# A change to a kernel

A Trainium2 kernel in Tile. Each change is traced through the code before it is run; then its result is given, and at the end why.

## The inputs

From the reference program:

~~~python
D_MODEL = 1024
BATCH = 1
SEQ = 512
DEPTH = 1
PLE_DIM = 256
RMS_EPS = 1e-6
ROPE_THETA = 10000.0
RET_HEADS = 8
RET_DK = D_MODEL // RET_HEADS
RET_DV = 2 * RET_DK
RET_CHUNK = 128
RET_QK_W = RET_HEADS * RET_DK
RET_V_W = RET_HEADS * RET_DV
NSA_HEADS = 16
NSA_GROUPS = 2
NSA_HPG = NSA_HEADS // NSA_GROUPS
NSA_DH = 64
NSA_Q_W = NSA_HEADS * NSA_DH
NSA_KV_W = NSA_GROUPS * NSA_DH
NSA_GATE_W = 3 * NSA_HEADS
CMP_LEN = 32
CMP_STRIDE = 16
CMP_HIDDEN = 256
SEL_BLOCK = 64
SEL_TOPN = 8
WINDOW = 512
NSA_QBLOCK = 64
FORCE_SCORE = 1e6
NEG_INF = -1e30
MLP_HIDDEN = 4 * D_MODEL
IN_SPLITS = [RET_QK_W, RET_QK_W, RET_V_W, RET_V_W, NSA_Q_W] + [NSA_KV_W] * 6 + [NSA_GATE_W]
D_IN = sum(IN_SPLITS)
kernel_name = "hybrid_retention_nsa_gated_block"
_drawn_inputs = setup_inputs
def setup_inputs(seed: int = 0) -> dict:
    key = jax.random.key(seed)
    ks = jax.random.split(key, 24)
    nrm = lambda k, shape, fan_in: jax.random.normal(k, shape, jnp.float32) * (fan_in ** -0.5)
    gain = lambda k, shape: 1.0 + 0.02 * jax.random.normal(k, shape, jnp.float32)
    L = DEPTH
    offs = jax.random.randint(ks[2], (BATCH, 1), 0, 1024, dtype=jnp.int32)
    return {
        "x": jax.random.normal(ks[0], (BATCH, SEQ, D_MODEL), jnp.float32),
        "p": jax.random.normal(ks[1], (DEPTH, BATCH, SEQ, PLE_DIM), jnp.float32),
        "positions": offs + jnp.arange(SEQ, dtype=jnp.int32)[None, :],
        "norm_mix_g": gain(ks[3], (L, D_MODEL)),
        "w_in": nrm(ks[4], (L, D_MODEL, D_IN), D_MODEL),
        "ret_gn_g": gain(ks[5], (L, RET_V_W)),
        "w_ret_o": nrm(ks[6], (L, RET_V_W, D_MODEL), RET_V_W),
        "cmp_pe_k": 0.1 * jax.random.normal(ks[7], (L, CMP_LEN, NSA_DH), jnp.float32),
        "cmp_k_w1": nrm(ks[8], (L, CMP_LEN * NSA_DH, CMP_HIDDEN), CMP_LEN * NSA_DH),
        "cmp_k_w2": nrm(ks[9], (L, CMP_HIDDEN, NSA_DH), CMP_HIDDEN),
        "cmp_pe_v": 0.1 * jax.random.normal(ks[10], (L, CMP_LEN, NSA_DH), jnp.float32),
        "cmp_v_w1": nrm(ks[11], (L, CMP_LEN * NSA_DH, CMP_HIDDEN), CMP_LEN * NSA_DH),
        "cmp_v_w2": nrm(ks[12], (L, CMP_HIDDEN, NSA_DH), CMP_HIDDEN),
        "w_nsa_o": nrm(ks[13], (L, NSA_Q_W, D_MODEL), NSA_Q_W),
        "w_merge_gate": nrm(ks[14], (L, D_MODEL, 2 * D_MODEL), D_MODEL),
        "w_out": nrm(ks[15], (L, D_MODEL, D_MODEL), D_MODEL),
        "norm_mlp_g": gain(ks[16], (L, D_MODEL)),
        "w_mlp_up": nrm(ks[17], (L, D_MODEL, MLP_HIDDEN), D_MODEL),
        "w_mlp_down": nrm(ks[18], (L, MLP_HIDDEN, D_MODEL), MLP_HIDDEN),
        "norm_ple_g": gain(ks[19], (L, D_MODEL)),
        "w_ple_gate": nrm(ks[20], (L, D_MODEL, D_MODEL), D_MODEL),
        "w_ple_proj": nrm(ks[21], (L, PLE_DIM, D_MODEL), PLE_DIM),
        "norm_final_g": gain(ks[22], (D_MODEL,)),
    }
def setup_inputs(seed=0):
    import zlib
    import numpy as np
    out = dict(_drawn_inputs(seed))
    spreads = {}
    factors = {'norm_mix_g': 4.362,
     'ret_gn_g': 8.0,
     'cmp_pe_k': 22.559,
     'cmp_pe_v': 30.16,
     'norm_mlp_g': 12.611,
     'norm_ple_g': 200.0,
     'norm_final_g': 22.487,
     'w_ple_gate': 21.688,
     'p': 8.0,
     'w_ple_proj': 8.0}
    for name, (base, spread) in spreads.items():
        noise = np.random.default_rng([zlib.crc32(name.encode()), seed]).standard_normal(out[name].shape)
        drawn = base * np.exp(spread * noise) if base else spread * noise
        out[name] = __import__('jax').numpy.asarray(drawn.astype(out[name].dtype))
    for name, factor in factors.items():
        out[name] = (out[name] * factor).astype(out[name].dtype)
    return out
~~~

## The kernel

This version passes the check below. Parts that the changes do not touch are left out, as marked.

~~~python
from contextlib import ExitStack
import numpy as np
import concourse.bass as bass
import concourse.tile as tile
from concourse import mybir
F32 = mybir.dt.float32
F32R = mybir.dt.float32r
I32 = mybir.dt.int32
AF = mybir.ActivationFunctionType
ALU = mybir.AluOpType
AX = mybir.AxisListType
PSUM = bass.MemoryType.PSUM
P = 128
S = 512
D = 1024
KT = D // P
NH = 8
NQ = 4
EPS = 1e-6
NEG = -1e30
GELU_C = 0.7978845608028654
MAGIC = 1.5 * 2.0**23
MAGIC_HI = 1.5 * 2.0**33
TWO_PI_1 = 6.28125
TWO_PI_2 = 0.00193500518798828125
TWO_PI_3 = 6.283185307179586 - TWO_PI_1 - TWO_PI_2
HALF_SHUFFLE = [(j + 16) % 32 for j in range(32)]
C_ID, C_CADD, C_C01 = 0, 128, 256
C_INVR, C_SGNR, C_INVN, C_SGNN = 288, 289, 291, 292
C_COLS = 294
G_MIX, G_MLP, G_PLE, G_GN = 0, 8, 16, 24
class Piece:
    def __init__(self, src, n=1024, width=512, keep=None):
        self.src, self.n, self.width = src, n, width
        self.keep = keep
        self.raw, self.hi, self.lo = None, {}, {}
    def parts(self, c0=0, c1=None):
        return [(self, i) for i in range(c0 // self.width, -(-(c1 or self.n) // self.width))] if self.width else [(self, 0)]
    def cols(self, c0, c1):
        i = c0 // self.width
        c = slice(c0 - i * self.width, c1 - i * self.width)
        return self.hi[i][:, c], self.lo[i][:, c]
class Item:
# ... lines 44 to 50 stand in the diff
    a, b = list(a), list(b)
    while a or b:
        if not b or (a and ca / ta <= cb / tb):
            ca += a[0].cost
            out.append(a.pop(0))
        else:
            cb += b[0].cost
            out.append(b.pop(0))
    return out
class Op:
    def __init__(self, eng, cost, fn, deps=(), prio=0.0, take=(), give=()):
        self.eng, self.cost, self.fn, self.deps, self.prio = eng, cost, fn, [d for d in deps if d], prio
        self.take, self.give = tuple(take), tuple(give)
        self.end = None
def arrange(ops, rings):
    lag = {"pe": 0.2, "act": 0.15, "dve": 0.15, "pool": 0.15, "dma": 0.0}
    free = dict.fromkeys(lag, 0.0)
    ring = {tag: [] for tag in rings}
    slot, out = {}, []
    ops = list(ops)
    while ops:
        best = None
        for i, op in enumerate(ops):
            t, ok = free[op.eng], True
            for d in op.deps:
                if d.end is None:
                    ok = False
                    break
                t = max(t, d.end + (lag[d.eng] if d.eng != op.eng else 0.06))
            if not ok:
                continue
            for tag in op.take:
                k = len(ring[tag]) - rings[tag]
                if k >= 0:
                    if ring[tag][k] is None:
                        ok = False
                        break
                    t = max(t, ring[tag][k])
            if ok and (best is None or (t, op.prio) < best[:2]):
                best = t, op.prio, i
        t, _, i = best
        op = ops.pop(i)
        op.end = free[op.eng] = t + op.cost
        for tag in op.take:
            slot[tag, op] = len(ring[tag])
            ring[tag].append(None)
        for tag, taker in op.give:
            ring[tag][slot[tag, taker]] = op.end + lag[op.eng]
        out.append(op)
    return out
def layer_kernel(tc: tile.TileContext, a: dict, out: bass.AP):
    with ExitStack() as ctx:
        _layer_kernel(ctx, tc, a, out)
def _layer_kernel(ctx, tc, a, out):
    nc = tc.nc
    pe, act, dve, pool, sp = nc.tensor, nc.scalar, nc.vector, nc.gpsimd, nc.sync
    ctx.enter_context(tc.manual_schedule())
    open_pools = {}
    P_ = {}
    def open_(name, **kw):
        g = tc.tile_pool(name=name, reuse_waits="tile", **kw)
        P_[name] = g.__enter__()
        open_pools[name] = g
        return P_[name]
    def close(*names):
        for n in names:
            open_pools.pop(n).__exit__(None, None, None)
    const = open_("const", bufs=1)
    wp = open_("wp", bufs=2)
    sm = open_("sm", bufs=2)
    dram = open_("dram", bufs=1, space=bass.MemoryType.DRAM)
    psp = open_("psp", bufs=1, space=PSUM)
    def bank(tag, shape=(P, S)):
        return psp.tile(list(shape), F32, tag=tag, name="ps_" + tag, bufs={"s": 2, "t": 2}.get(tag, 1))
    psp.tile([P, 2 * S], F32, tag="s", name="ps_s", bufs=2)
    order, pieces_ = [], []
# ... lines 127 to 133 stand in the diff
            sp.dma_start(p.raw, p.src)
    def split(n, low=True, eng=dve):
# ... lines 136 to 142 stand in the diff
        if not p.width:
            return
        c = slice(i * p.width, min((i + 1) * p.width, p.n))
        if i not in p.hi:
            p.hi[i] = part_tile(p, i, c, "hi")
            act.activation(p.hi[i], p.raw[:, c], AF.Copy)
# ... lines 149 to 155 stand in the diff
        while issued[0] < len(pieces_) and (issued[0] < 3 or pieces_[issued[0] - 3] in done):
            issue(pieces_[issued[0]])
    def defer(fn):
        deferred.append(fn)
    def run(items):
        for it in items:
            order.extend(it.parts)
        for p, _ in order:
            if p not in pieces_:
                pieces_.append(p)
        n = 0
        for it in items:
            for _ in it.parts:
                if not it.apart:
                    split(n)
                n += 1
            if it.pe:
                it.pe()
            for p, _ in it.parts:
# ... lines 175 to 182 stand in the diff
                for fn in [deferred.pop(0) for _ in range(len(deferred))]:
                    fn()
            if it.post:
                it.post()
    def mm3(ps, sh, sl, mh, ml, first, last):
        pe.matmul(ps, sh, mh, start=first, stop=False)
        pe.matmul(ps, sh, ml, start=False, stop=False)
        pe.matmul(ps, sl, mh, start=False, stop=last)
    def dense(tag, pieces, xs, post, nsub=2, off=0):
        st = {}
        get, nk = xs
        mats = [(pieces[(k + off) // 8], (k + off) % 8 * P, k) for k in range(nk)]
        its, seen = [], set()
        for part in np.array_split(np.arange(nk), nsub):
            mine = [mats[i] for i in part]
            new = []
            for p, c, _ in mine:
                for q in p.parts(c, c + P):
                    if q not in seen:
                        seen.add(q)
                        new.append(q)
            def go(mine=mine):
                if "ps" not in st:
                    st["ps"] = bank(tag)
                x = get()
                for p, c, k in mine:
                    mm3(st["ps"], *p.cols(c, c + P), *x[k], k == 0, k == nk - 1)
            fin = (lambda: post(st["ps"])) if part[-1] == nk - 1 else None
            its.append(Item(0.65 * len(mine), go, fin, new))
        return its
    def rsqrt(v, n, tag, eng=dve):
        yi = sm.tile([P, n], I32, tag=tag + "y", name="rs_y")
        q = sm.tile([P, n], F32, tag=tag + "q", name="rs_q")
        r = sm.tile([P, n], F32, tag=tag + "r", name="rs_r")
        y = yi.bitcast(F32)
        dve.tensor_scalar(yi, v.bitcast(I32), -0.5, float(0x5F3759DF), op0=ALU.mult, op1=ALU.add)
        def then(o, x, c, op, z):
            if eng is pool:
                eng.tensor_single_scalar(x, x, c, op=op)
                eng.tensor_tensor(o, x, z, op=ALU.mult)
            else:
                eng.scalar_tensor_tensor(o, x, c, z, op0=op, op1=ALU.mult)
        eng.tensor_tensor(q, y, y, op=ALU.mult)
        eng.tensor_tensor(q, q, v, op=ALU.mult)
        eng.tensor_scalar(r, q, 0.375, -1.25, op0=ALU.mult, op1=ALU.add)
        eng.tensor_tensor(r, r, q, op=ALU.mult)
        then(y, r, 1.875, ALU.add, y)
        eng.tensor_tensor(q, y, y, op=ALU.mult)
        then(q, q, -0.5, ALU.mult, v)
        then(y, q, 1.5, ALU.add, y)
        return y
    def parts(pool_, t, tag, name, late=False, **kw):
        hi = pool_.tile(list(t.shape), F32R, tag=tag + "h", name=name + "h", **kw)
        lo = pool_.tile(list(t.shape), F32R, tag=tag + "l", name=name + "l", **kw)
        act.activation(hi, t, AF.Copy)
        low = lambda: dve.tensor_tensor(lo, t, hi.bitcast(F32), op=ALU.subtract)
        if late:
            defer(low)
        else:
            low()
        return hi, lo
    T = {"blk": {}}
    cst = const.tile([P, C_COLS], F32, name="cst")
    gains = const.tile([P, 40], F32, name="gains")
    ident = cst[:, C_ID : C_ID + P]
    ident_r = const.tile([P, P], F32R, name="ident_r")
    mask_r = const.tile([P, 256], F32R, name="mask_r")
    ones = const.tile([P, 2], F32, name="ones")
    half_pi = const.tile([P, 1], F32, name="half_pi")
    gate = const.tile([P, NQ, 48], F32, name="gate")
    pp_dram = dram.tile([P, NQ, D], F32, name="pp_dram")
    def token_rstd(accs, tag):
        def sums():
            ps = bank("t")
# ... lines 257 to 260 left out
        def after():
            v = sm.tile([P, NQ], F32, tag=tag + "v", name="v")
            dve.tensor_scalar(v, T["ss"][:, 0 : 2 * NQ].rearrange("p (t o) -> p t o", o=2)[:, :, 0], 1.0 / D, EPS, op0=ALU.mult, op1=ALU.add)
            T[tag] = rsqrt(v, NQ, tag)
        return Item(0.3, sums, after)
    def over_partitions(tag, dst):
        def go():
            T["bc"] = bank("t")
            for t in range(NQ):
                pe.matmul(T["bc"][:, t * P : (t + 1) * P], T[tag][:, t : t + 1].broadcast_to([P, P]), ident, start=True, stop=True)
        return Item(0.9, go, lambda: act.activation(dst(), T["bc"], AF.Copy))
    items = []
    add = items.append
    def table(pool_, name, ci, cs, tmp):
# ... lines 275 to 289 left out
        def ends():
            ang, kk, _, _ = T[name]
# ... lines 292 to 300 left out
    def load_positions(t):
        for i in range(2):
            sp.dma_start(t[64 * i : 64 * i + 64], a["positions"][:, i * (S // 2) : (i + 1) * (S // 2)].broadcast_to([64, S // 2]))
# ... lines 304 to 308 left out
    w_pp = [Piece(a["w_ple_proj"][i]) for i in range(2)]
    NV = 304
    w_nv = [Piece(a["w_nvg"][:, 3 * c : min(3 * c + 3, KT), :].rearrange("p k n -> p (k n)"), NV * min(3, KT - 3 * c), NV) for c in range(3)]
    def start():
# ... lines 313 to 329 left out
        for k in range(2):
            sp.dma_start(pT[:, k, :], a["pT"][:, k, :])
            if k == 0:
                issue(w_pp[0])
        for k in range(0, KT, 2):
            sp.dma_start(xT[:, k : k + 2, :], a["xT"][:, k : k + 2, :])
        issue(w_pp[1])
        sp.dma_start(cst, a["consts"])
        sp.dma_start(gains, a["gains"])
# ... lines 339 to 342 left out
        T["p"] = [parts(ap, pT[:, k, :], f"p{k}", "p") for k in range(2)]
# ... lines 344 to 359 left out
    for nh in range(2):
        for t in range(NQ):
            def go(nh=nh, t=t):
                w = w_pp[nh]
                T["pp"] = bank(("d", "v")[t % 2])
# ... lines 365 to 367 left out
            def post(nh=nh, t=t):
                sb = P_["a0"].tile([P, S], F32, tag="pps", name="pp_sb", bufs=8)
                if nh == 0 and t % 2:
# ... lines 371 to 373 left out
                sp.dma_start(pp_dram[:, t, nh * S : (nh + 1) * S], sb)
                if nh == 0 and t < 3:
                    square_x(2 * t)
                    square_x(2 * t + 1)
            early = {(0, 0): w_pp[0].parts(), (0, 2): w_pp[1].parts(), (1, 1): [(w_nv[0], 0), (w_nv[0], 1)]}
            add(Item(1.3, go, post, early.get((nh, t), ()), 0))
            if (nh, t) == (1, 0):
# ... lines 381 to 413 left out
    for k in range(KT):
        add(Item(0, None, lambda k=k: make_h(k + 2) if k + 2 <= KT else None))
        def go(k=k):
            if k == 0:
                T["nv"] = [bank(x, (P, NV)) for x in ("d", "v", "s", "s")]
# ... lines 419 to 422 left out
        add(Item(1.5, go, post_nv if k == KT - 1 else None, w_nv[k // 3].parts(k % 3 * NV, (k % 3 + 1) * NV) if k > 1 else (), 2))
    def cmp_start():
# ... lines 425 to 428 left out
        sp.dma_start(T["pes"], a["cmp_pe"])
        sp.dma_start(T["w2"], a["cmp_w2"])
        T["mask"] = n1.tile([P, 256], F32, tag="gl1", name="mask")
        sp.dma_start(T["mask"], a["mask"])
# ... lines 433 to 458 left out
    def post_key(br):
        def post(ps):
            t1 = rope_nsa(ps, 0.125)
            for g in range(2):
                r_ = slice(64 * g, 64 * g + 64)
                o_ = slice(64 * (1 - g), 64 * (1 - g) + 64)
                src = t1[r_].rearrange("p (b j) -> p b j", b=NQ)
                d1 = T["kc1"][g][:, 32:].rearrange("p (b r j) -> p b r j", b=NQ, r=2)[:, :, br, :]
                d2 = T["kc2"][g][:, 32:].rearrange("p (b r j) -> p b r j", b=NQ, r=2)[:, :, br, :]
                act.activation(d1[r_], src, AF.Copy)
                act.activation(d1[o_], src, AF.Copy)
                pool.tensor_tensor(d2[r_], src, d1[r_].bitcast(F32), op=ALU.subtract)
                pool.tensor_tensor(d2[o_], src, d1[r_].bitcast(F32), op=ALU.subtract)
        return post
    vc = dense("t", [Piece(a["w_nsa"][1])], hs, post_vc)
    items += [vc[0], table_n[1], vc[1], Item(0, lambda: close("nw", "a0"))]
    items += dense("t", [Piece(a["w_nsa"][0])], hs, post_kc)
    items += dense("d", [Piece(a["w_nsa"][2])], hs, post_key(0))
    items += dense("v", [Piece(a["w_nsa"][3])], hs, post_key(1))
    def compress(i):
        w1 = [Piece(a["cmp_w1"][i, c], width=0) for c in range(4)]
        st = {}
        its = []
        for c in range(4):
            def go(c=c):
                if c == 0:
                    st["pc"] = bank("st"[i])
                for j in range(4):
                    jj = 4 * c + j
                    pe.matmul(st["pc"][0:62, 0:256], T["blk"][i][:, jj, 0:62], w1[c].raw[:, j * 256 : (j + 1) * 256], start=jj == 0, stop=jj == 15)
# ... lines 489 to 499 left out
            its.append(Item(1.7, go, post, w1[c].parts()))
# ... lines 501 to 505 left out
        its.append(Item(0, None, gelu))
        def turn():
            st["pt"] = bank("t", (P, 2, 64))
# ... lines 509 to 513 left out
        its.append(Item(0.3, turn, turned))
        def second():
            p2 = st["p2"] = bank("t", (P, 2, 64))
# ... lines 517 to 540 left out
        its.append(Item(0.3, second, store))
# ... lines 542 to 549 left out
    R = [dict() for _ in range(NH)]
    def rope_ret(h, which):
        def post(ps):
# ... lines 553 to 560 left out
            R[h][which] = parts(rw, t1, "r" + which, "r" + which, late=True)
        return post
    def head_dense(h):
        its = []
        def dec():
            R[h]["sil"] = P_["rw"].tile([P, 2, S], F32, tag="sil", name="sil", bufs=2)
        its.append(Item(0, dec))
        for e in range(2):
# ... lines 569 to 572 left out
            its += dense("dv"[e], [Piece(a["w_ret_qkg"][h, 2 + e])], hs, post_g)
        wv = [Piece(a["w_ret_v"][h, c]) for c in range(2)]
# ... lines 575 to 585 left out
        for k2 in range(4):
            def go(k2=k2):
                if k2 == 0:
                    R[h]["pv"] = [bank("d", (P, 2, 256)), bank("v", (P, 2, 256))]
                if k2 == 2:
                    R[h]["dec"] = P_["rw"].tile([P, S], F32, tag="dec", name="dec")
                    sp.dma_start(R[h]["dec"], a["decay"][h])
# ... lines 593 to 597 left out
            its.append(Item(2.6, go, post_v if k2 == 3 else None, [(wv[k2 // 2], k2 % 2)]))
        its += dense("t", [Piece(a["w_ret_qkg"][h, 0])], hs, rope_ret(h, "q"))
        its += dense("t", [Piece(a["w_ret_qkg"][h, 1])], hs, rope_ret(h, "k"))
        return its
    def head_core(h):
        r = R[h]
        r["in"] = []
        its = []
        def inner(m2):
            def go():
                r["pi"] = [bank("t"), bank("t")]
# ... lines 609 to 613 left out
            def post():
                for i in range(2):
# ... lines 616 to 619 left out
                    r["in"].append(parts(P_["rw"], t[:, :n], f"in{mb}", "in", late=True))
            return Item(0.8, go, post)
        its += [inner(0), inner(1)]
        def go():
            po = r["po"] = bank("s", (P, NQ, 256))
# ... lines 625 to 630 left out
        def post():
# ... lines 632 to 640 left out
            rs = rsqrt(ve, NQ, "gn", pool)
            on = r["on"] = P_["rw"].tile([P, NQ, 256], F32, tag="on", name="on")
# ... lines 643 to 646 left out
        its.append(Item(3.3, go, post))
        def turn():
            r["pt"] = bank("s", (P, 2, S))
# ... lines 650 to 652 left out
        def gated():
            r["ret"] = []
            for e in range(2):
# ... lines 656 to 662 left out
                r["ret"].append((hi, lo))
        its.append(Item(0.9, turn, gated))
        return its
    def ret_out(pr):
        its = []
        for n2 in range(KT // 2):
            p = Piece(a["w_ret_o"][pr, n2])
# ... lines 670 to 679 left out
    def mixed(dense_items, core_items, at=(2, 3, 5, 8)):
        o, core, n = [], dict(zip(at, core_items)), 0
        for it in dense_items:
            o.append(it)
            if it.cost > 2:
                n += 1
                if n in core:
                    o.append(core.pop(n))
        return o + list(core.values())
    d0 = head_dense(0)
    items.append(Item(0, ret_start))
    c1, c0 = compress(1), compress(0)
    steps = [[x] for x in c1[:5] + c0[:1] + c1[5:6] + c0[1:2] + c1[6:] + c0[2:]]
    n = 0
    for it in d0:
        add(it)
        if it.cost > 2:
            if steps:
                items += steps.pop(0)
# ... lines 699 to 701 left out
            elif n == 6:
                add(table_r[1])
            n += 1
    for h in range(1, NH):
        its = mixed(head_dense(h), head_core(h - 1))
        if h == 1:
            i = [i for i, it in enumerate(its) if it.cost > 2]
            for k, st in reversed(list(enumerate(steps))):
                its[i[2 * k + 1] + 1 : i[2 * k + 1] + 1] = st
            its.append(Item(0, lambda: close("n1")))
        items += its
        if h % 2 == 0:
            items += ret_out(h // 2 - 1)
# ... lines 715 to 732 left out
    def q_items(i, tag):
        def post(ps):
            for fn in q_rope(i // 2, i % 2, lambda: ps):
                fn()
        return dense(tag, [Piece(a["w_nsa"][4 + i])], hs, post)
    add(Item(0, lambda: open_("q", bufs=2)))
    items += mixed(sum((q_items(i, "dv"[i % 2]) for i in range(3)), []), head_core(NH - 1), (2, 3, 4, 6))
    add(Item(0, lambda: close("rw")))
    items += weave(q_items(3, "t"), ret_out(3))
# ... lines 742 to 748 left out
    class Unit:
        def __init__(self, quad, qt):
            self.quad, self.qt, self.g = quad, qt, quad // 2
            self.qs = slice(qt * P, (qt + 1) * P)
            self.nk = (qt + 1) * P
            self.blocks = [(kb, br) for kb in range(qt + 1) for br in range(2)]
            if qt == 3:
                self.spans, self.base = [(0, 512, 32), (512, 1024, 544)], 0
            else:
                self.spans, self.base = [(224, 512, 0)] + ([(512, 512 + 256 * qt, 288)] if qt else []), 256
            self.t, self.pt = {}, {}
# ... lines 760 to 766 left out
        def scores(self, j):
            qc = q_cat[self.quad]
            k1, k2 = T["kc1"][self.g], T["kc2"][self.g]
            if j == 0:
                self.begin()
                if self.qt == 3:
                    self.pc = bank("t", (P, 4, 32))
# ... lines 774 to 776 left out
            s = self.s[j] = bank("s", (P, 2 * S))
# ... lines 778 to 787 left out
        def maxima(self, j):
# ... lines 789 to 792 left out
            elif j == 0:
# ... lines 794 to 825 left out
        def turn_c(self):
            self.ptc = bank("t")
# ... lines 828 to 834 left out
        def out_c(self):
            self.po = bank("v")
            pe.matmul(self.po, T["vcmp"][:, self.g, :], self.pch, start=True, stop=False)
        def turn(self, i):
            kb, br = self.blocks[i]
            self.t[i] = bank("t")
# ... lines 841 to 846 left out
        def low(self, i):
            lo = P_["aw"].tile([P, S], F32R, tag="ptl", name="ptl", bufs=2)
            dve.tensor_tensor(lo, self.t[i], self.pt[i][0].bitcast(F32), op=ALU.subtract)
            self.pt[i].append(lo)
        def out(self, i):
            kb, br = self.blocks[i]
            w = T["vcat"][:, br, self.g, kb, :]
            hi, lo = self.pt.pop(i)
# ... lines 855 to 865 left out
        def ops(self, index, q_ready, before):
            out = []
            def op(*x, **kw):
                out.append(Op(*x, prio=index, **kw))
# ... lines 870 to 872 left out
            cols = sum(hi - lo for lo, hi, _ in self.spans)
            tag = f"pr{qt}"
            s, mx, ex = [], [], []
            for j in range(4):
                first = j == 0
                s.append(op("pe", cols / 1200 + 0.11 + 0.85 * (first and qt == 3), lambda j=j: self.scores(j), q_ready + s[-1:],
                            take=["s"] + [tag] * first + ["t"] * (first and qt == 3)))
                mx.append(op("dve", 0.07 + self.nk / 480 + (0.1 if qt < 3 else 0.2 * first), lambda j=j: self.maxima(j), s[-1:],
                             give=[("t", s[0])] * (first and qt == 3)))
                ex.append(op("act", 2 * m, lambda j=j: self.exponentials(j), mx[-1:], give=[("s", s[-1])]))
# ... lines 883 to 887 left out
            tc_ = op("pe", 0.44, self.turn_c, [gated, before], take=["t"])
            hc = op("act", 0.48, self.high_c, [tc_], take=["pch"])
            lc = op("dve", 0.6, self.low_c, [hc], give=[("t", tc_)])
            last = op("pe", 0.22, self.out_c, [lc], take=["v"], give=[("pch", hc)])
            first, t = last, tc_
            for i in range(nb):
                t = op("pe", 0.44, lambda i=i: self.turn(i), [scale[i], t], take=["t"], give=[(tag, s[0])] * (i == nb - 1))
                hi = op("act", 0.48, lambda i=i: self.high(i), [t], take=["pth"])
                lo = op("dve", 0.6, lambda i=i: self.low(i), [hi], take=["ptl"], give=[("t", t)])
                last = op("pe", 0.43, lambda i=i: self.out(i), [lo, last], give=[("pth", hi), ("ptl", lo)])
            low = op("act", 0.48, self.take_low, [last], take=["ol"])
            op("dve", 0.67, self.take_sum, [low], give=[("ol", low), ("v", first)])
            return out, s, t
    def fill_ops(p, prio, post):
        st = {}
        out = []
        def op(*x, prio=prio, **kw):
            out.append(Op(*x, prio=prio, **kw))
            return out[-1]
        raw = op("dma", 3.5, None, take=["raw"])
        his, los = [], []
        for i in range(2):
            his.append(op("act", 0.52, lambda i=i: split_part(p, i, False), [raw], take=["hi"], prio=prio - 2))
            los.append(op(("pool", "dve")[i], (1.23, 0.6)[i], lambda i=i: split_part(p, i, True, (pool, dve)[i]), his[-1:] + los[-1:], take=["lo"], give=[("raw", raw)] * i, prio=prio - 2))
        last = None
        for k, it in enumerate(dense("d", [p], hs, lambda ps: st.update(ps=ps), 8)):
            i = k // 4
            last = op("pe", 0.65, it, [los[i], last], take=["d"] * (k == 0), give=[("hi", his[i]), ("lo", los[i])] * (k % 4 == 3))
            if k == 0:
                first = last
        post(op, lambda: st["ps"], last, first)
        return out
    def gate_ret(n, prio):
        o = lambda: T["o_ret"][:, n, :]
        def post(op, ps, last, first):
            th = op("act", 0.48, lambda: act.activation(ps(), ps(), AF.Tanh, scale=0.5), [last])
            op("dve", 0.66, lambda: dve.scalar_tensor_tensor(o(), ps(), 1.0, o(), op0=ALU.add, op1=ALU.mult), [th], give=[("d", first)])
        return fill_ops(Piece(a["w_merge_gate"][n]), prio, post)
    th = {}
    def gate_nsa(n, prio):
# ... lines 928 to 930 left out
        def post(op, ps, last, first):
            op("act", 0.48, lambda: tanh(ps), [last], give=[("d", first)])
        return fill_ops(Piece(a["w_merge_gate"][8 + n]), prio, post)
    q_done = {0: [], 1: [], 2: [], 3: []}
    q_taken = {}
    def q_fill(i, prio):
        quad, pr = i // 2, i % 2
        def post(op, ps, last, first):
            rope, hi, lo = q_rope(quad, pr, ps)
            r = op("dve", 2.0, rope, [last], take=["nr"], give=[("d", first)])
            x = op("pool", 1.25, None, [r])
            h = op("act", 1.04, hi, [x], take=["q"] * (pr == 0))
            if pr == 0:
                q_taken[quad] = h
            q_done[quad].append(op("pool", 2.46, lo, [h], give=[("nr", r)]))
        return fill_ops(Piece(a["w_nsa"][4 + i]), prio, post)
# ... lines 947 to 949 left out
    for quad in (0, 1):
        q_taken[quad] = Op("dma", 0.0, None, take=["q"])
    ops = [q_taken[0], q_taken[1]] + sum(fill, [])
    scored, turned = {}, None
    for i, u in enumerate(units):
        mine, s_, turned = u.ops(i, q_done[u.quad], turned)
        ops += mine
        scored.setdefault(u.quad, []).extend(s_)
    for quad, s_ in scored.items():
        ops.append(Op("dma", 0.0, None, s_, give=[("q", q_taken[quad])]))
    rings = {"s": 2, "t": 2, "v": 1, "d": 1, "pth": 2, "ptl": 2, "pch": 1, "ol": 1, "raw": 3, "hi": 4, "lo": 4, "nr": 1, "q": 2}
    rings.update({f"pr{qt}": 1 for qt in range(NQ)})
    for op in arrange(ops, rings):
        if isinstance(op.fn, Item):
            op.fn.apart, op.fn.look, op.fn.cost = True, 0, 0
            add(op.fn)
        elif op.fn:
            add(Item(0, op.fn))
# ... lines 968 to 980 left out
    def nsa_parts(quad):
        for p in range(2):
            T["nsa_p"].append(parts(P_["np"], T["nsa"][quad][:, p, :], f"n{quad}{p}", "np"))
    def gate_items(n):
# ... lines 985 to 987 left out
        return dense(next_bank(), [Piece(a["w_merge_gate"][8 + n])], hs, post)
    def merge_items(n):
        def post_m(ps):
# ... lines 991 to 997 left out
            ms.append((hi, lo))
        return dense(next_bank(), [Piece(a["w_nsa_o"][n])], (lambda: T["nsa_p"], KT), post_m)
    for q, it in enumerate(gate_items(3) + gate_items(3 + 1)):
        items += [it, Item(0, None, lambda q=q: nsa_parts(q))]
    for n in range(KT):
        items += merge_items(n)
        if n + 3 + 2 < KT:
            items += gate_items(n + 3 + 2)
# ... lines 1006 to 1010 left out
        T["rb1"] = xp.tile([P, S], F32, name="rb1")
        open_("ew", bufs=2)
    add(Item(0, out_start))
    def gained(n, g, acc):
        hi, lo = T["gx"][n]
        x = T["x1"][n]
        gc = gains[:, g + n : g + n + 1]
        act.activation(hi, x, AF.Copy, scale=gc)
        dve.scalar_tensor_tensor(lo, x, gc, hi.bitcast(F32), op0=ALU.mult, op1=ALU.subtract)
        if n == 0:
            T[acc] = P_["ew"].tile([P, S], F32, tag="acc", name="acc")
            act.activation(T[acc], x, AF.Square)
        else:
            sq = P_["ew"].tile([P, S], F32, tag="sq", name="sq")
            act.activation(sq, x, AF.Square)
            dve.tensor_tensor(T[acc], T[acc], sq, op=ALU.add)
    for n in range(KT):
        def load_x(n=n):
            T["xs", n] = P_["ew"].tile([P, S], F32, tag="xs", name="xs")
            sp.dma_start(T["xs", n], a["xT"][:, n, :])
        def post_x(ps, n=n):
            dve.tensor_tensor(T["x1"][n], ps, T["xs", n], op=ALU.add)
            gained(n, G_MLP, "acc1")
        add(Item(0, load_x))
        items += dense(next_bank(), [Piece(a["w_out"][n])], (lambda: ms, KT), post_x)
    gxs = (lambda: T["gx"], KT)
    hid = {}
    def up(hf, i):
        def post(ps):
            t = P_["ew"].tile([P, S], F32, tag="t1", name="relu")
            dve.scalar_tensor_tensor(t, ps, 0.0, T["rb1"], op0=ALU.max, op1=ALU.mult)
            hi = P_["hid"].tile([P, S], F32R, tag=f"hh{i}", name="hh")
            lo = P_["hid"].tile([P, S], F32R, tag=f"hl{i}", name="hl")
            act.activation(hi, t, AF.Square)
            dve.tensor_tensor(t, t, t, op=ALU.mult)
            dve.tensor_tensor(lo, t, hi.bitcast(F32), op=ALU.subtract)
            hid[hf, i] = hi, lo
        return dense(("d", "v", "s", "s")[i % 4], [Piece(a["w_mlp_up"][16 * hf + i])], gxs, post)
    def down(hf, n):
        def post(ps):
            x = T["x1"][n]
            dve.tensor_tensor(x, ps, x, op=ALU.add)
            if hf == 1:
                gained(n, G_PLE, "acc2")
        ps_ = [Piece(a["w_mlp_down"][hf, n, c]) for c in range(2)]
        return dense(("d", "v", "s", "s")[n % 4], ps_, (lambda: [hid[hf, i] for i in range(16)], 16), post, 4)
    bc = over_partitions("n1", lambda: T["rb1"])
    ups = [up(0, i) for i in range(16)]
    posts = []
    for u in ups[:2]:
        posts.append(u[-1].post)
        u[-1].post = None
    def mlp_start():
        close("mp", "th", "nf", "nx", "h")
        fp = open_("fp", bufs=1, side="right")
        T["ppf"] = fp.tile([P, NQ, D], F32, name="pp")
        T["gf"] = fp.tile([P, D], F32, name="gf")
        T["x2t"] = fp.tile([P, NQ, D], F32, name="x2t")
        T["ss2"] = fp.tile([P, NQ, 3], F32, name="ss2")
        open_("hid", bufs=1, side="right")
    def load_pp():
        sp.dma_start(T["ppf"], pp_dram)
        sp.dma_start(T["gf"], a["norm_final_g"].broadcast_to([P, D]))
    add(Item(0, mlp_start))
    items += ups[0] + [token_rstd(("acc1",), "n1")] + ups[1] + [bc, Item(0, None, posts[0]), Item(0, None, posts[1])]
    items += sum(ups[2:], [])
    items += sum((down(0, n) for n in range(KT)), [])
    add(Item(0, load_pp))
    items += sum((up(1, i) for i in range(16)), [])
    items += sum((down(1, n) for n in range(KT)), [])
# ... lines 1081 to 1086 stand in the diff
        def go():
            T["xt"] = bank("t")
            for k in range(4):
                pe.transpose(T["xt"][:, k * P : (k + 1) * P], T["x1"][4 * f2 + k][:, t * P : (t + 1) * P], ident)
        return Item(0.44, go, lambda: dve.tensor_tensor(T["x2t"][:, t, f], T["xt"], T["ppf"][:, t, f], op=ALU.add))
    def rhalf():
        T["rh"] = sm.tile([P, NQ], F32, tag="rh", name="rh")
        dve.tensor_scalar_mul(T["rh"], T["n2"], 0.5)
    pw = {}
    def finish(t, c0, c1, ps, col):
        f = slice(c0, c1)
        x = lambda: T["x2t"][:, t, f]
        st = {}
        def gate_():
            st["th"] = P_["ew"].tile([P, S], F32, tag="t1", name="pth")
            act.activation(st["th"][:, : c1 - c0], ps(), AF.Tanh, scale=T["rh"][:, t : t + 1])
        def take():
            th = st["th"][:, : c1 - c0]
            dve.tensor_tensor(th, th, T["ppf"][:, t, f], op=ALU.mult)
            dve.tensor_tensor(x(), x(), th, op=ALU.add)
        def square():
            sq = P_["ew"].tile([P, S], F32, tag="sq", name="sq")
            act.activation(sq[:, : c1 - c0], x(), AF.Square, accum_out=T["ss2"][:, t, col : col + 1])
            pool.tensor_tensor(x(), x(), T["gf"][:, f], op=ALU.mult)
        return gate_, take, square
    def deliver(t, cols):
        ss = T["ss2"][:, t, :]
        v = sm.tile([P, 1], F32, tag="fv", name="fv")
# ... lines 1115 to 1121 stand in the diff
        for i in range(2):
            sp.dma_start(out[t * P : (t + 1) * P, i * S : (i + 1) * S], o[:, i * S : (i + 1) * S])
    w_pg = [[Piece(a["w_ple_gate"][nh, c], keep="fw" if nh else None) for c in range(4)] for nh in range(2)]
    def ple(nh, t, k, ps, c0=0, c1=S):
        kk = k % 2
        w = w_pg[nh][k // 2].cols(kk * S + c0, kk * S + c1)
        mm3(ps[:, : c1 - c0], T["gx"][k][0][:, t * P : (t + 1) * P], T["gx"][k][1][:, t * P : (t + 1) * P], *w, k == 0, k == KT - 1)
    first = []
    for k in range(KT):
        for t in range(NQ):
            def go(k=k, t=t):
                if k == t == 0:
# ... lines 1134 to 1163 stand in the diff
    k, n = w.shape
    return w.reshape(k // D, KT, P, n // P, P).transpose(0, 3, 2, 1, 4).reshape(k // D, n // P, P, KT * P)
def _wide(w, n, kt):
    k, m = w.shape
    return w.reshape(k // (P * kt), kt, P, m // n, n).transpose(3, 0, 2, 1, 4).reshape(m // n, k // (P * kt), P, kt * n)
def _constants():
    c = np.zeros((P, C_COLS), np.float32)
    i = np.arange(P)
    c[:, C_ID : C_ID + P] = np.eye(P)
    causal = np.where(i[None, :] <= i[:, None], 0.0, NEG).astype(np.float32)
    n = np.arange(32)
    for qt in range(NQ):
        seen = 16 * n[None, :] + 31 <= (qt * P + i)[:, None]
        c[:, C_CADD + 32 * qt : C_CADD + 32 * qt + 32] = np.where(seen, 0.0, NEG)
        if qt == 0:
            c[:, C_C01 : C_C01 + 32] = seen
    def inv(dim):
        e = np.arange(0, dim, 2, dtype=np.float32) / np.float32(dim)
        return (10000.0 ** -(e.astype(np.float64))).astype(np.float32)
    c[:, C_INVR] = inv(128)[i % 64]
    c[:, C_SGNR] = 1.0
    c[:, C_SGNR + 1] = -1.0
    c[:, C_INVN] = inv(64)[(i % 64) // 32 * 16 + i % 16]
    c[:, C_SGNN] = c[:, C_SGNN + 1] = np.where(i % 32 < 16, -1.0, 1.0)
    m = np.arange(P)[:, None]
    j = np.arange(S)[None, :]
    decay = np.stack([np.where(j >= m, (1.0 - 2.0 ** (-5.0 - h)) ** np.maximum(j - m, 0), 0.0) * 128**-0.5 for h in range(NH)])
    return c, np.concatenate([causal, causal], 1), decay.astype(np.float32)
def layout(x, p, positions, norm_mix_g, w_in, ret_gn_g, w_ret_o, cmp_pe_k, cmp_k_w1, cmp_k_w2, cmp_pe_v, cmp_v_w1, cmp_v_w2,
           w_nsa_o, w_merge_gate, w_out, norm_mlp_g, w_mlp_up, w_mlp_down, norm_ple_g, w_ple_gate, w_ple_proj, norm_final_g):
    c, mask, decay = _constants()
    w = w_in[0]
    col = np.cumsum([0, 1024, 1024, 2048, 2048, 1024] + [128] * 6 + [48])
    rq, rk, rv, rg, nq, kc, vc, ksl, vsl, kw, vw, ng = (w[:, s:e] for s, e in zip(col[:-1], col[1:]))
    perm = np.concatenate([np.arange(0, 16), np.arange(32, 48), np.arange(16, 32), np.arange(48, 64)])
    def rot(v):
        return v.reshape(D, -1, 64)[:, :, perm].reshape(D, -1)
    def cols(v):
        return v.reshape(-1, P).T
    def w1(v, pm):
        return v.reshape(16, 2, 64, 256)[:, :, pm, :].reshape(16, P, 256).reshape(4, 4, P, 256).transpose(0, 2, 1, 3).reshape(4, P, 1024)
    def pe_(v, pm):
        return v.reshape(16, 2, 64)[:, :, pm].reshape(16, P).T
    def w2(v):
        return np.concatenate([v, v], 1).reshape(2, P, P).transpose(1, 0, 2)
    ident = np.arange(64)
    rqk = np.stack([_tiles(rq)[0], _tiles(rk)[0]], 1)
    rgt = _tiles(rg)[0].reshape(NH, 2, P, 1024)
    return {
        "consts": c,
        "mask": mask,
        "decay": decay,
        "gains": np.concatenate([cols(norm_mix_g[0]), cols(norm_mlp_g[0]), cols(norm_ple_g[0]), cols(ret_gn_g[0])], 1),
        "positions": positions.reshape(1, S),
        "xT": x[0].T.reshape(KT, P, S).transpose(1, 0, 2),
        "pT": p[0, 0].T.reshape(2, P, S).transpose(1, 0, 2),
        "w_ple_proj": _wide(w_ple_proj[0], S, 2)[:, 0],
        "w_ret_qkg": np.concatenate([rqk, rgt], 1),
        "w_ret_v": _wide(rv, 256, 4),
        "w_ret_o": w_ret_o[0].reshape(4, 4, P, 4, 2, P).transpose(0, 3, 2, 4, 1, 5).reshape(4, 4, P, 1024),
        "w_nsa": _tiles(np.concatenate([rot(kc), vc, rot(ksl), rot(kw), rot(nq)], 1))[0],
        "w_nvg": np.concatenate([vsl, vw, ng], 1).reshape(KT, P, 304).transpose(1, 0, 2),
        "cmp_pe": np.stack([pe_(cmp_pe_k[0], perm), pe_(cmp_pe_v[0], ident)], 1),
        "cmp_w1": np.stack([w1(cmp_k_w1[0], perm), w1(cmp_v_w1[0], ident)]),
        "cmp_w2": np.stack([w2(cmp_k_w2[0][:, perm]), w2(cmp_v_w2[0])], 1),
        "w_nsa_o": _tiles(w_nsa_o[0])[0],
        "w_merge_gate": _tiles(w_merge_gate[0])[0],
        "w_out": _tiles(w_out[0])[0],
        "w_mlp_up": _tiles(w_mlp_up[0])[0],
        "w_mlp_down": _tiles(w_mlp_down[0]).reshape(2, 2, KT, P, 1024).transpose(0, 2, 1, 3, 4),
        "w_ple_gate": _wide(w_ple_gate[0], S, 2),
        "norm_final_g": norm_final_g.reshape(1, D),
    }
def kernel(**inputs):
# ... lines 1238 to 1241 left out
    for name, v in layout(**{k: np.asarray(v) for k, v in inputs.items()}).items():
# ... lines 1243 to 1250 left out
~~~

## The check

Each version is built for the chip and then run in the instruction-level simulator with its race detector on. The run must end, and the outputs must be finite and agree with the reference within bounds. A version can fail by a data race, a semaphore race, a deadlock, NaN or inf, wrong values, a read of memory that it has not written, or a refusal by the build. The simulator fills memory that was never written with NaN and refuses most reads of bytes that still belong to an earlier tile. Tile gives a tile its slot at its first write; tiles of one tag take their slots in the order in which the code first writes them, while other ready work may be reordered; a deadlock over slots is found when the kernel is built.

## Change 1, to the kernel above

~~~diff
--- before.py
+++ after.py
@@ -30,9 +30,9 @@
 C_COLS = 294
 G_MIX, G_MLP, G_PLE, G_GN = 0, 8, 16, 24
 class Piece:
-    def __init__(self, src, n=1024, width=512, keep=None):
+    def __init__(self, src, n=1024, width=512, keep=None, mark=0):
         self.src, self.n, self.width = src, n, width
-        self.keep = keep
+        self.keep, self.mark = keep, mark
         self.raw, self.hi, self.lo = None, {}, {}
     def parts(self, c0=0, c1=None):
         return [(self, i) for i in range(c0 // self.width, -(-(c1 or self.n) // self.width))] if self.width else [(self, 0)]
@@ -44,7 +44,7 @@
     def __init__(self, cost, pe=None, post=None, parts=(), look=None, apart=False):
         self.cost, self.pe, self.post, self.parts = cost, pe, post, tuple(parts)
         self.apart = apart
-        self.look = (4 - sum(not p.keep for p, _ in self.parts) if self.parts else 0) if look is None else look
+        self.look = (4 - len(self.parts) if self.parts else 0) if look is None else look
 def weave(a, b):
     ta, tb = sum(i.cost for i in a) or 1, sum(i.cost for i in b) or 1
     out, ca, cb = [], 0.0, 0.0
@@ -127,7 +127,11 @@
     deferred = []
     done, issued = set(), [0]
     def issue(p):
-        if p.raw is None:
+        if p.keep:
+            if p.raw is None:
+                p.raw = P_[p.keep].tile([P, p.n], F32, name=f"raw_{p.keep}_{p.mark}")
+                sp.dma_start(p.raw, p.src)
+        elif p.raw is None:
             assert pieces_[issued[0]] is p
             issued[0] += 1
             p.raw = wp.tile([P, p.n], F32, tag="raw", name="raw", bufs=3)
@@ -136,7 +140,7 @@
         split_part(*order[n], low, eng)
     def part_tile(p, i, c, tag):
         if p.keep:
-            return P_[p.keep].tile([P, c.stop - c.start], F32R, name=f"{tag}_{pieces_.index(p)}_{i}")
+            return P_[p.keep].tile([P, c.stop - c.start], F32R, name=f"{tag}_{p.keep}_{p.mark}_{i}")
         return wp.tile([P, c.stop - c.start], F32R, tag=tag, name=tag, bufs=4)
     def split_part(p, i, low=True, eng=dve):
         issue(p)
@@ -149,7 +153,7 @@
         if low and i not in p.lo:
             p.lo[i] = part_tile(p, i, c, "lo")
             eng.tensor_tensor(p.lo[i], p.raw[:, c], p.hi[i].bitcast(F32), op=ALU.subtract)
-            if c.stop == p.n:
+            if c.stop == p.n and not p.keep:
                 used(p)
     def used(p):
         done.add(p)
@@ -175,8 +179,8 @@
                 if not p.width:
                     used(p)
             ahead, j = it.look, n
-            while ahead and j < len(order) and order[j][0].raw and order[j][0].keep in (None, *open_pools):
-                ahead -= bool(order[j][0].width) and not order[j][0].keep
+            while ahead and j < len(order) and order[j][0].raw:
+                ahead -= bool(order[j][0].width)
                 split(j, ahead > 0)
                 j += 1
             if it.pe and it.cost > 0.25:
@@ -1081,6 +1085,8 @@
     def ple_start():
         close("hid")
         open_("fw", bufs=1, side="right")
+        for p in w_pg[1]:
+            issue(p)
     add(Item(0, ple_start))
     def turn_x(t, f2):
         f = slice(f2 * S, (f2 + 1) * S)
@@ -1115,13 +1121,13 @@
         dve.tensor_scalar(v, ss[:, 0:1], 1.0 / D, EPS, op0=ALU.mult, op1=ALU.add)
         for c in range(1, cols):
             dve.scalar_tensor_tensor(v, ss[:, c : c + 1], 1.0 / D, v, op0=ALU.mult, op1=ALU.add)
-        r = rsqrt(v, 1, "fn")
+        r = rsqrt(v, 1, "fn", pool if t < NQ - 1 else dve)
         o = P_["ew"].tile([P, D], F32, tag="o", name="o")
         act.activation(o[:, 0:S], T["x2t"][:, t, 0:S], AF.Copy, scale=r[:, 0:1])
         dve.tensor_scalar_mul(o[:, S:], T["x2t"][:, t, S:], r[:, 0:1])
         for i in range(2):
             sp.dma_start(out[t * P : (t + 1) * P, i * S : (i + 1) * S], o[:, i * S : (i + 1) * S])
-    w_pg = [[Piece(a["w_ple_gate"][nh, c], keep="fw" if nh else None) for c in range(4)] for nh in range(2)]
+    w_pg = [[Piece(a["w_ple_gate"][nh, c], keep="fw" if nh else None, mark=c) for c in range(4)] for nh in range(2)]
     def ple(nh, t, k, ps, c0=0, c1=S):
         kk = k % 2
         w = w_pg[nh][k // 2].cols(kk * S + c0, kk * S + c1)
@@ -1134,30 +1140,36 @@
                     for i, x in enumerate(("d", "v", "s", "s")):
                         pw[0, i] = bank(x)
                 ple(0, t, k, pw[0, t])
-            first.append(Item(0.65, go, None, [(w_pg[t // 2][k // 2], k % 2)] if t % 2 == 0 else ()))
+            first.append(Item(0.65, go, None, [(w_pg[0][k // 2], k % 2)] if t == 0 else ()))
+            if k > 1 and t % 2:
+                first.append(Item(0.0, None, lambda i=2 * (k - 2) + t // 2: split_part(w_pg[1][i // 2], i % 2, True, pool)) if 2 * (k - 2) + t // 2 < 8 else Item(0))
     turns = [turn_x(t, f2) for f2 in range(2) for t in range(NQ)]
     items += weave(first[:16], turns[:4])
     items += [token_rstd(("acc2",), "n2"), Item(0, None, rhalf)]
     items += weave(first[16:], turns[4:])
-    behind = []
+    behind, late = [], []
+    def finished(steps, *after):
+        gate_, take, square = steps
+        behind.extend([gate_] + late + [take])
+        late[:] = [square, *after]
     for t in range(NQ):
-        behind += [Item(0, None, f) for f in finish(t, 0, S, lambda t=t: pw[0, t], 0)]
+        finished(finish(t, 0, S, lambda t=t: pw[0, t], 0))
+    banks = iter("ttdvs")
     for t in range(NQ):
         for c0, c1 in ([(0, S)] if t < NQ - 1 else [(0, S // 2), (S // 2, S)]):
             for k2 in range(4):
                 def go(t=t, c0=c0, c1=c1, k2=k2):
                     if k2 == 0:
-                        pw[1, t, c0] = bank("t")
+                        pw[1, t, c0] = bank(next(banks))
                     for k in (2 * k2, 2 * k2 + 1):
                         ple(1, t, k, pw[1, t, c0], c0, c1)
                 add(Item(1.3, go))
                 for _ in range(2):
                     if behind:
-                        add(behind.pop(0))
-            behind += [Item(0, None, f) for f in finish(t, S + c0, S + c1, lambda t=t, c0=c0, n=c1 - c0: pw[1, t, c0][:, :n], 1 + (c0 > 0))]
-            if c1 == S:
-                behind.append(Item(0, None, lambda t=t: deliver(t, 2 + (t == NQ - 1))))
-    items += behind
+                        add(Item(0, None, behind.pop(0)))
+            after = [lambda t=t: deliver(t, 2 + (t == NQ - 1))] if c1 == S else []
+            finished(finish(t, S + c0, S + c1, lambda t=t, c0=c0, n=c1 - c0: pw[1, t, c0][:, :n], 1 + (c0 > 0)), *after)
+    items += [Item(0, None, f) for f in behind + late]
     run(items)
     close("fw", "fp", "ew", "xp", "psp", "dram", "sm", "wp", "const")
 def _tiles(w):
~~~

### Trace

1. The hunks, in diff order.
- `Piece` gains `mark`.
- `Item.look` counts all parts rather than only the unkept ones.
- `issue` gets a branch for kept pieces: a raw tile in `P_[p.keep]` named `raw_fw_c`, filled by an sp DMA, outside the `issued` counter.
- `part_tile` names come from `keep` and `mark`.
- `split_part` skips `used(p)` for kept pieces.
- The look-ahead loop drops its keep tests.
- `ple_start` issues four kept raws.
- `deliver` gives `rsqrt` to pool for t < 3.
- `first` lists only `w_pg[0]` parts and adds split items for `w_pg[1]` on pool.
- The tail is reordered through `finished`/`late`, and its PSUM tags become `"ttdvs"`.

2. Are the piece counters still consistent? `pieces_` is filled only from `it.parts`. After the change, `w_pg[1]` appears in no item's parts, so it enters neither `order` nor `pieces_`. The kept branch of `issue` never reaches `assert pieces_[issued[0]] is p` and never advances `issued`. `used` is skipped by `if c.stop == p.n and not p.keep`, so `done` holds only ring pieces. The test `pieces_[issued[0] - 3] in done` thus speaks of the three-slot `raw` ring alone. The counter closes.

3. Do the `order` indices match for nh=0? The t == 0 item of each k carries `(w_pg[0][k // 2], k % 2)`: k=0 gives (0,0), k=1 gives (0,1), k=4 gives (2,0), k=7 gives (3,1). `ple(0,...)` calls `cols(kk*512, kk*512+512)`, so i = kk, the half just split. `look` is 4 − 1 = 3. From k=0 the loop splits parts 1 and 2 fully and part 3 with hi only, since `ahead > 0` is then false. The hi ring holds parts 0 to 3, which is four of `bufs=4`. The t=1..3 matmuls of k=0 still read part 0 after this, and part 0 is not displaced. Part 4 is created after the k=1, t=0 item, when all k=0 matmuls are already emitted. The lo ring holds three. No slot cycle arises.

4. Does the look-ahead from the last `down` items reach a closed pool now that the `open_pools` test is gone? `order` holds no kept piece, so every tile it creates comes from `wp`, which is open. That question has no remaining case.

5. Are all eight halves of `w_pg[1]` split before use? The index is 2(k−2)+t//2 for odd t. k=2 gives 0 and 1, k=3 gives 2 and 3, k=5 gives 6 and 7, and k=6 gives 8, which becomes `Item(0)`. The lambda binds i as a default. `split_part(w_pg[1][i // 2], i % 2, True, pool)` covers pieces 0..3, halves 0 and 1. All 44 entries of `first` are emitted through the two `weave` calls, which keep the order of `a`. The nh=1 matmuls come later, so `hi[i]` and `lo[i]` exist and are written before `ple(1,...)` reads them.

6. Who writes the kept raws? `ple_start` opens `fw` and then calls `issue(p)`, which does `sp.dma_start(p.raw, p.src)` on the whole [128,1024] tile. The later `issue` inside `split_part` finds raw set. Names are `raw_fw_0..3` and `hi_fw_c_i`/`lo_fw_c_i`, all distinct, so with `bufs=1` none shares a slot by name. The closure reads `w_pg` during `run`, after its assignment.

7. Space: raw 4 × 4 KiB, hi 8 × 2 KiB and lo 8 × 2 KiB make 48 KiB per partition. `hid`, closed just before on the same side, held 32 tiles of 2 KiB, or 64 KiB. The pool fits in what it replaces.

8. Can the early DMAs deadlock? They overwrite `hid` bytes and must wait for the last `down(1, n)` matmuls, holding the sp queue behind them. Those matmuls need weights whose DMAs were emitted earlier on sp. `w_pg[0][3]` may come behind the kept raws on sp, but nothing before the kept raws needs it. ACT's copy of a kept half waits for its DMA, and that DMA waits only on earlier work. Every edge points backwards in code order, so there is no cycle.

9. Is pool legal for these operands? The low split subtracts two SBUF tensors into an SBUF F32R tile. `rsqrt(v, 1, "fn", pool)` works on `sm` tiles of [128,1], all in SBUF. The Trainium skill's PSUM page bars GpSimd from PSUM only, and no operand here is there. In the pool form, `then(y, r, 1.875, ADD, y)` does r += 1.875 and then y = r·y, and `then(q, q, -0.5, MULT, v)` gives −0.5·q·v; both equal the fused forms. The initial integer step stays on dve. Consecutive pool instructions use the same partitions, so the GPSIMD page's cross-core warning does not bite, and Tile orders the rest.

10. Does the reordered tail keep its dependences? The first four `finished` calls give: gate0, take0, gate1, sq0, take1, gate2, sq1, take2, gate3, sq2, take3, with `late=[sq3]`; 11 entries. Block t=0 pops 8, through take2. Then gate10, sq3, take10 are appended, making 6, and block t=1 pops all. It leaves gate11, sq10, deliver0, take11. Here deliver0 follows sq0 (column 0) and sq10 (column 1), and the pool multiply by `gf` sits inside each square. The last block pops gate13a, sq12, deliver2, take13a. Finally come gate13b, sq13a, take13b, sq13b, deliver3, so columns 0, 1 and 2 are written before `deliver(3, 3)`. Each `th` is taken before the next gate makes a new `t1` tile. `behind.extend([gate_] + late + [take])` copies `late` before it is replaced, so no entry is lost.

11. PSUM reuse: `next(banks)` is drawn at k2 == 0 in five blocks, so t0→t, t1→t, t2→d, t3a→v, t3b→s. Bank d held `pw[0,0]`, read by gate0 in block t=0, two blocks before. Bank v held `pw[0,1]`, read by gate1. The new s takes the slot of `pw[0,2]`, read by gate2, also popped in block t=0. The two t slots follow the last two turns, whose dve adds are already emitted. Is any nh=1 bank overwritten before its gate? Each letter's later reuse is absent, and the two t blocks use two slots. 3a and 3b lie in different banks, so their `start` flags cannot clear each other's bits.

12. WAR on `x2t`: ACT's Square reads a region, then pool multiplies it in place, then `deliver` reads it. These are tracked tile accesses emitted in that order. The take that follows a delayed square touches another t or another column range.

13. Weighing: no fault was found. The riskiest new access is the DMA into `raw_fw_c` over former `hid` bytes, closed by `close("hid")` ahead of `open_("fw", ...)` with tile reuse waits. Next is the d/v/s reuse, closed by gates 0 to 2 being popped in block t=0. Lines 175 onward of `run` are partly unseen but hold no dependence on kept pieces in what is printed. The forecast is that the version will pass.

Verdict before the run: it passes the check (chance of passing: 92 in 100).

### Result

The version passed the check.

## Why change 1 passed

A near version deadlocked:

~~~text
DeadlockException: Deadlock detected!
Tile raw_kept_11131 (needed by I-11132, InstDMACopy from kernel.py::133) is waiting for a slot of tag 'raw_kept' (without tag= or offset=, a tile's tag is its name) of pool 'fw' (bufs=1); all of that tag's slots are held by raw_kept_11129.
Tile hi_kept_11217 (needed by I-11218, InstActivation from kernel.py::152) is waiting for a slot of tag 'hi_kept' (without tag= or offset=, a tile's tag is its name) of pool 'fw' (bufs=1); all of that tag's slots are held by hi_kept_11201.
If the tiles on a line above must be live at the same time, raise bufs= for their tag or give some of them another tag.
  line 1259, in kernel: with tile.TileContext(nc) as tc:
~~~

From that version to this one:

~~~diff
--- before.py
+++ after.py
@@ -31,7 +31,7 @@
 G_MIX, G_MLP, G_PLE, G_GN = 0, 8, 16, 24
 class Piece:
-    def __init__(self, src, n=1024, width=512, keep=None):
+    def __init__(self, src, n=1024, width=512, keep=None, mark=0):
         self.src, self.n, self.width = src, n, width
-        self.keep = keep
+        self.keep, self.mark = keep, mark
         self.raw, self.hi, self.lo = None, {}, {}
     def parts(self, c0=0, c1=None):
@@ -130,5 +130,5 @@
         if p.keep:
             if p.raw is None:
-                p.raw = P_[p.keep].tile([P, p.n], F32, name="raw_kept")
+                p.raw = P_[p.keep].tile([P, p.n], F32, name=f"raw_{p.keep}_{p.mark}")
                 sp.dma_start(p.raw, p.src)
         elif p.raw is None:
@@ -141,5 +141,5 @@
     def part_tile(p, i, c, tag):
         if p.keep:
-            return P_[p.keep].tile([P, c.stop - c.start], F32R, name=f"{tag}_kept")
+            return P_[p.keep].tile([P, c.stop - c.start], F32R, name=f"{tag}_{p.keep}_{p.mark}_{i}")
         return wp.tile([P, c.stop - c.start], F32R, tag=tag, name=tag, bufs=4)
     def split_part(p, i, low=True, eng=dve):
@@ -1128,5 +1128,5 @@
         for i in range(2):
             sp.dma_start(out[t * P : (t + 1) * P, i * S : (i + 1) * S], o[:, i * S : (i + 1) * S])
-    w_pg = [[Piece(a["w_ple_gate"][nh, c], keep="fw" if nh else None) for c in range(4)] for nh in range(2)]
+    w_pg = [[Piece(a["w_ple_gate"][nh, c], keep="fw" if nh else None, mark=c) for c in range(4)] for nh in range(2)]
     def ple(nh, t, k, ps, c0=0, c1=S):
         kk = k % 2
~~~

The version could most easily have broken over slots in `fw`. A tile without `tag=` or `offset=` takes its name as tag, as the message states, and the pool opens with `bufs=1`. The change makes four kept raws, eight hi and eight lo tiles, all meant to live together. `name=f"raw_{p.keep}_{p.mark}"` and `name=f"{tag}_{p.keep}_{p.mark}_{i}"`, with `mark=c`, give twenty distinct tags, so each tile has its own slot.

The near version named them `raw_kept` and `f"{tag}_kept"`. Its message shows `raw_kept_11131` waiting behind `raw_kept_11129`, and `hi_kept_11217` behind `hi_kept_11201`. The tensor instructions are not named. Likely, the first hi is read by the nh=1 matmuls of every token block, t=0 to 3, while block t=0 already needs the later hi tiles. The first can therefore not be released in time.

Before the change, `pieces_.index(p)` kept hi and lo names apart, and raws came from the three-slot `raw` ring. Now `w_pg[1]` is in no item's parts and so not in `pieces_`; `mark` does that work.

The deciding rule comes from the message and the code. The build found the near version's cycle, so no program of it existed. The pass does not show how a chip behaves; not run.

The trace in hindsight. Step 6 decided it: "all distinct, so with `bufs=1` none shares a slot by name". Step 13 ranks other accesses as riskier, but the pass rests on step 6.

Step 13 is false where it says "Lines 175 onward of `run` are partly unseen": the diff prints that stretch in full, from `if not p.width:` to `if it.pe and it.cost > 0.25:`, and the kernel prints what follows.

The other counts hold on a recount: 44 entries, 11 closures with 8 popped in block t=0, 48 KiB of kept tiles against 64 KiB of `hid`.

The pass settles, for the simulator, the doubts in steps 7, 8 and 11 about space, the early DMAs and bank reuse. No step guessed at a left-out line.

To carry over. When a change keeps several tiles alive at once in a `bufs=1` pool, without `tag=`, `offset=` or a `bufs=` of their own, check that each tile's name is unique, since the name is its tag and equal names share one slot.
